# A change to a kernel

A Trainium2 kernel in raw Bass. Each change is traced through the code before it is run; then its result is given, and at the end why.

## The inputs

From the reference program:

~~~python
D_MODEL = 1024
BATCH = 1
SEQ = 256
DEPTH = 2
CTX_LEN = 256
GRID_W = 64
N_HEADS = 8
HEAD_DIM = 64
ATT_W = N_HEADS * HEAD_DIM
WIN_ROWS = 8
WIN_COLS = 16
HY_W = 512
HY_ORDER = 2
HY_SHORT = 3
HY_EMB = 33
HY_BANDS = (HY_EMB - 1) // 2
HY_FILT = 64
HY_DECAY_TARGET = 1e-2
HY_FAST_PCT = 0.3
HY_SLOW_PCT = 1.5
HY_MAX_DECAY = math.log(HY_DECAY_TARGET) / HY_FAST_PCT
HY_MIN_DECAY = math.log(HY_DECAY_TARGET) / HY_SLOW_PCT
HY_DECAY_SHIFT = 0.05
PROJ_W = 3 * ATT_W + 3 * HY_W + 2 * D_MODEL
D_FF = 2816
N_EXPERTS = 8
TOP_K = 2
N_DENSE = (DEPTH + 1) // 2
N_MOE = DEPTH // 2
N_MOD = 6
EPS = 1e-6
kernel_name = "hybrid_na_hyena_moe_dit_block"
_drawn_inputs = setup_inputs
def setup_inputs(seed: int = 0) -> dict:
    key = jax.random.key(seed)
    ks = jax.random.split(key, 32)
    f32 = jnp.float32
    def nrm(k, shape, s):
        return s * jax.random.normal(k, shape, f32)
    D = D_MODEL
    return {
        'x': nrm(ks[0], (BATCH, SEQ, D), 1.0),
        'c': nrm(ks[1], (BATCH, D), 1.0),
        'ctx': nrm(ks[2], (BATCH, CTX_LEN, D), 1.0),
        'c_ctx': nrm(ks[3], (D,), 1.0),
        'w_mod': nrm(ks[4], (DEPTH, D, N_MOD * D), 0.5 * D ** -0.5),
        'b_mod': nrm(ks[5], (DEPTH, N_MOD * D), 0.02),
        'norm1_g': 1.0 + nrm(ks[6], (DEPTH, D), 0.02),
        'norm2_g': 1.0 + nrm(ks[7], (DEPTH, D), 0.02),
        'w_in': nrm(ks[8], (DEPTH, D, PROJ_W), D ** -0.5),
        'rpb': nrm(ks[9], (DEPTH, N_HEADS, 2 * WIN_ROWS - 1, 2 * WIN_COLS - 1), 0.1),
        'hy_conv_w': nrm(ks[10], (DEPTH, HY_SHORT, 3 * HY_W), HY_SHORT ** -0.5),
        'hy_conv_b': nrm(ks[11], (DEPTH, 3 * HY_W), 0.02),
        'hy_w1': nrm(ks[12], (DEPTH, HY_EMB, HY_FILT), HY_EMB ** -0.5),
        'hy_b1': nrm(ks[13], (DEPTH, HY_FILT), 0.1),
        'hy_w2': nrm(ks[14], (DEPTH, HY_FILT, HY_FILT), HY_FILT ** -0.5),
        'hy_b2': nrm(ks[15], (DEPTH, HY_FILT), 0.1),
        'hy_w3': nrm(ks[16], (DEPTH, HY_FILT, HY_ORDER * HY_W), 0.05 * HY_FILT ** -0.5),
        'hy_freq': 1.0 + nrm(ks[17], (DEPTH, 2, HY_FILT), 0.02),
        'hy_bias': nrm(ks[18], (DEPTH, HY_ORDER, HY_W), 0.5),
        'w_pa': nrm(ks[19], (DEPTH, ATT_W, D), ATT_W ** -0.5),
        'w_pb': nrm(ks[20], (DEPTH, HY_W, D), HY_W ** -0.5),
        'w_o': nrm(ks[21], (DEPTH, D, D), D ** -0.5),
        'ffn_w1': nrm(ks[22], (N_DENSE, D, D_FF), D ** -0.5),
        'ffn_w3': nrm(ks[23], (N_DENSE, D, D_FF), D ** -0.5),
        'ffn_w2': nrm(ks[24], (N_DENSE, D_FF, D), D_FF ** -0.5),
        'moe_router': nrm(ks[25], (N_MOE, D, N_EXPERTS), D ** -0.5),
        'moe_w1': nrm(ks[26], (N_MOE, N_EXPERTS, D, D_FF), D ** -0.5),
        'moe_w3': nrm(ks[27], (N_MOE, N_EXPERTS, D, D_FF), D ** -0.5),
        'moe_w2': nrm(ks[28], (N_MOE, N_EXPERTS, D_FF, D), D_FF ** -0.5),
        'final_g': 1.0 + nrm(ks[29], (D,), 0.02),
    }
def setup_inputs(seed=0):
    import zlib
    import numpy as np
    out = dict(_drawn_inputs(seed))
    spreads = {}
    factors = {'norm1_g': 6.966,
     'norm2_g': 15.917,
     'rpb': 48.185,
     'hy_conv_b': 8.0,
     'hy_b1': 3.435,
     'hy_b2': 2.899,
     'hy_freq': 8.0,
     'final_g': 8.87}
    for name, (base, spread) in spreads.items():
        noise = np.random.default_rng([zlib.crc32(name.encode()), seed]).standard_normal(out[name].shape)
        drawn = base * np.exp(spread * noise) if base else spread * noise
        out[name] = __import__('jax').numpy.asarray(drawn.astype(out[name].dtype))
    for name, factor in factors.items():
        out[name] = (out[name] * factor).astype(out[name].dtype)
    return out
~~~

## The kernel

This version passes the check below. Parts that the changes do not touch are left out, as marked.

~~~python
import math
from contextlib import ExitStack
import numpy as np
import concourse.bass as bass
from concourse import mybir
F32 = mybir.dt.float32
R32 = mybir.dt.float32r
U32 = mybir.dt.uint32
ALU = mybir.AluOpType
ACT = mybir.ActivationFunctionType
AX = mybir.AxisListType.X
P = 128
D = 1024
DK = D // P
L = 256
TOK = 2 * L
# ... lines 17 to 19 left out
HEADS, HD = 8, 64
GRID, WIN = 64, 16
# ... lines 22 to 24 left out
NE = 8
BLK = 256
# ... lines 27 to 41 left out
N_SMALL = sum(c for _, c in SMALL)
POS_AT, FW1_AT, FW2_AT, FB_AT, N_MLP = 0, 256, 384, 448, 452
MOD_U, U_U, QKV_U, MERGE_U, WO_U, UP_U, DOWN_U = 24, 6, 6, 16, 4, 22, 16
MRING = 4
# ... lines 46 to 52 stand in the diff
N_MOD = 6
CHUNK_AT = (SCALE1, SHIFT1, GATE1, SHIFT2, SCALE2, GATE2)
MROWS, MROW_RING, BOTH_ROWS = 20, 3, 8
MROW_STEPS = [(v, h, s) for v in range(MROWS) for h in range(2) for s in range(v >= BOTH_ROWS, 2)]
MROW_LOADS = (0, 5, 7, 9, 12, 16)
CAP, GRP = 96, 32
PASSES = 3
ROUNDS = 3
FF_W = (256, 256, 192)
UNIT_KB = 8
# ... lines 63 to 68 stand in the diff
GATHER_STEPS = (4, 8, 8)
# ... lines 70 to 76 left out
def units_of(kind, r):
    return 3 if kind == "down" and r == 2 else 4
def rows_before(e):
# ... lines 80 to 85 stand in the diff
        stages = [("u", U_U), ("qkv", QKV_U), ("merge", MERGE_U), ("wo", WO_U)]
# ... lines 87 to 92 left out
def build(nc, t, out):
    base, n_units = unit_bases()
    top = ExitStack()
    with top:
        def sem(name):
            return top.enter_context(nc.semaphore(name))
        def sb(stack, name, shape, dt=F32):
            return stack.enter_context(nc.sbuf_tensor(name, shape, dt))
        with ExitStack() as instead_of_x:
            first_row = sb(instead_of_x, "token_rows_a", [P, 2, D])
            second_row = sb(instead_of_x, "token_rows_b", [P, 2, D])
# ... lines 104 to 108 left out
        X = sb(top, "x_residual", [P, DK, TOK])
# ... lines 110 to 124 left out
        router = part_of("moe_router", "p (k e) -> p k e", k=DK)
        ones = sb(top, "ones", [P, P])
# ... lines 127 to 129 left out
        mod = sb(top, "modulation", [P, 2 * MCH, 2])
        na1 = sb(top, "norm1_scale", [P, DK, 2])
        na2 = sb(top, "norm2_scale", [P, DK, 2])
# ... lines 133 to 137 left out
        PS = top.enter_context(nc.psum_tensor("psum", [P, 8, 512], F32))
        st = ExitStack()
        raw = sb(st, "raw_units", [P, 2, 2048])
        WH = sb(st, "units_hi", [P, 2, 2048], R32)
        WL = sb(st, "units_lo", [P, 2, 2048], R32)
        m1 = ExitStack()
        mring = sb(m1, "mod_units", [P, MRING, 2048])
# ... lines 145 to 150 left out
        def place(name, kb, shape, dt=F32):
            with ExitStack() as here:
                if kb:
                    sb(here, "gap_" + name, [P, int(kb * 256)])
                return sb(here, name, shape, dt)
# ... lines 156 to 160 left out
        UV = place("hyena_v", 27, [P, 4, TOK])
        UX = [place("hyena_x1", 35, [P, 4, TOK]), place("hyena_x2", 43, [P, 4, TOK])]
# ... lines 163 to 168 left out
        def mod_rows(l, i):
            return mrow if l or 2 <= i < LATE_TRIP else mrow0[:]
# ... lines 171 to 180 left out
        mslots = [place("mod0_units_a", 84, [P, 2048]), place("mod0_units_b", 92, [P, 2048]),
# ... lines 182 to 187 stand in the diff
        Y = place("product_spectrum", 59, [BINS, 3, HY_W])
# ... lines 189 to 202 left out
        OAH = place("att_out_hi", 8, [P, 4, TOK], R32)
        OAL = place("att_out_lo", 16, [P, 4, TOK], R32)
        MH = place("merged_hi", 51, [P, DK, TOK], R32)
        ML = place("merged_lo", 67, [P, DK, TOK], R32)
        part = place("hyena_part", 28, [P, DK, TOK])
        sgs = [place("sig_0", 83, [P, 2, TOK]), place("sig_1", 87, [P, 2, TOK])]
# ... lines 209 to 215 left out
        def at(name, kb, shape, dt=F32):
            with ExitStack() as here:
                if kb:
# ... lines 219 to 224 stand in the diff
        iot = at("iota", 124.5, [P, ROUNDS * CAP])
# ... lines 226 to 253 left out
        key = at("place_keys", 162.0, [P, NE])
# ... lines 255 to 262 left out
        router_n = at("router_scaled", 128.5, [P, DK, NE])
        router_s = at("router_shifted", 128.75, [P, DK, NE])
# ... lines 265 to 269 left out
        shift_sum = at("router_shift_sum", 129.3125, [P, NE])
# ... lines 271 to 281 left out
        unit_done = sem("unit_done")
        evac = sem("evac")
        dve_chain = sem("dve_chain")
        s_ready = sem("s_ready")
# ... lines 286 to 292 stand in the diff
        setup_done = sem("setup_done")
# ... lines 294 to 301 left out
        a_s, a_sc, a_ex, a_t, a_pt, a_o = (sem("a_" + s) for s in ("s", "sc", "ex", "t", "pt", "o"))
# ... lines 303 to 307 left out
        m_sig, m_sum, m_hi, m_lo = (sem("m_" + s) for s in ("sig", "sum", "hi", "lo"))
# ... lines 309 to 311 left out
        r_pe, r_mask, r_rank, r_ev, h_tr, h_ev, h_lo = (sem("r_" + s) for s in
            ("pe", "mask", "rank", "ev", "htr", "hev", "hlo"))
        r_top = sem("r_top")
        router_ready, shift_ready, tok_sq, tok_sum_ready, tok_root_ready, tok_ready = (sem("r_" + s) for s in
            ("scaled", "shift", "sq", "sum", "root", "scale"))
        flag_ready = sem("flag_ready")
# ... lines 318 to 324 stand in the diff
        x_pe, x_act, x_dve, gate_ready = (sem("x_" + s) for s in ("turned", "act", "dve", "gate_diag"))
# ... lines 326 to 328 left out
        t_sq, t_sum, t_bias, t_root = (sem("t_" + s) for s in ("sq", "sum", "bias", "root"))
# ... lines 330 to 336 stand in the diff
                return mslots_late[n][:]
            if n < MRING - 1:
                return mslots[n][:]
            return mslot1[:] if i == 1 else mslot2[:]
# ... lines 341 to 347 left out
        att_steps = [[(qc, h) for qc in range(2 * l, 4) for h in range(HEADS)] for l in range(2)]
# ... lines 349 to 382 left out
        def gather_evictions(i, j):
            kp = DK // GATHER_STEPS[i]
            to, of = gather_out(i, j)
# ... lines 386 to 403 stand in the diff
            rows = slice(GRP * q, GRP * (q + 1))
            if rounds(g, e) == 2:
                return PS[rows, 4 + rr, 0:BLK], q % 2, 2 * rr + q // 2, True
# ... lines 407 to 412 left out
        def _(sp):
            def load(u, s, dst, src):
                sp.dma_start(dst, src).then_inc(raw_in[s], 16)
            def free(u):
                if not isinstance(u, int) or u >= 2:
                    sp.wait_ge(lo_done, u - 1)
# ... lines 419 to 422 left out
            def mod_load(i, n):
                into = m0_in if i else m_in
                sp.dma_start(mslot(0, i, n), unit(t["w_mod"][0], MRING * CHUNK_AT[i] + n)).then_inc(into[n], 16)
            for l in range(2):
# ... lines 427 to 471 left out
                if l == 0:
# ... lines 473 to 476 left out
                    def down_loads(i):
                        for s in range(2):
                            free(b["down"] + 2 * i + s)
                            load(0, s, raw[:, s, 0:11 * P], unit(t["ffn_w2"], 2 * i + s))
                    with sp.Fori(0, DK) as i:
# ... lines 482 to 489 stand in the diff
                at_place_of = {0: None}
                for e, kind, r in SEQ:
                    if e not in at_place_of:
                        if e == 1 and g == 0:
                            sp.wait_ge(order_ready, 1)
                        at_place_of[e] = sp.value_load(order_i[0:1, e:e + 1], min_val=0, max_val=NE - 1)
# ... lines 496 to 515 stand in the diff
                experts(1)
                experts(2)
            for h in range(2):
                sp.wait_ge(o_ready, h + 1)
                sp.dma_start(out[0:P, h * 512:(h + 1) * 512], XT[:, 0, h * 512:(h + 1) * 512]).then_inc(out_done, 16)
            sp.wait_ge(out_done, 64)
        @block.gpsimd
        def _(pool):
            def load(dst, src, s):
                pool.dma_start(dst, src).then_inc(s, 16)
# ... lines 526 to 543 left out
            for l in range(2):
# ... lines 545 to 557 left out
                pool.wait_ge(unit_done, base[l]["u"] + 1 - l)
# ... lines 559 to 561 left out
                load(mask[:], t["mask"], bias_in)
# ... lines 563 to 568 stand in the diff
            pool.wait_ge(g_pe, GATHER_STEPS[0])
# ... lines 570 to 575 stand in the diff
                                            bass.IndirectOffsetOnAxis(ap=row_i[:, 2 * c + j:2 * c + j + 1], axis=0)).then_inc(row_in[c][j], 16)
        @block.scalar
        def _(act):
            A = nc.scalar.activation
            def hi(u, s, half, n=2048):
                act.wait_ge(raw_in[s], 16 * half + 16)
                if not isinstance(u, int) or u >= 2:
                    act.wait_ge(unit_done, u - 1)
                A(WH[:, s, 0:n], raw[:, s, 0:n], ACT.Copy).then_inc(hi_done, 1)
# ... lines 585 to 595 left out
            def norm_square(q, k):
# ... lines 597 to 601 left out
                slot = k % 2
# ... lines 603 to 632 left out
            for l in range(2):
# ... lines 634 to 760 left out
                for i in range(4):
# ... lines 762 to 766 left out
                        merge_hi(16)
# ... lines 768 to 778 stand in the diff
                    if l == 0 or n < 2:
# ... lines 780 to 806 left out
                else:
                    for part, pair, c, a, b_, to in ((0, 1, 0, 0, 512, 0), (0, 1, 1, 0, 512, 512), (1, 2, 0, 0, 256, 0), (1, 2, 1, 0, 256, 256), (2, 3, 0, 256, 512, 512), (2, 3, 1, 256, 512, 768)):
                        act.wait_ge(h_tr, 2 * pair + c + 1)
# ... lines 810 to 814 left out
                    A(tok_root[:], tok_sum[:], ACT.Sqrt, bias=eps[:, 0:1], scale=1.0 / D).then_inc(tok_root_ready, 1)
            def tokens_hi(hf):
                for c in range(2):
                    A(HTH[:, c, hf * 512:(hf + 1) * 512], PS[:, XTB[2 * hf + c], :], ACT.Identity,
                      scale=tok_scale[:, c:c + 1]).then_inc(h_ev, 1)
            act.wait_ge(tok_ready, 1)
            for hf in range(2):
# ... lines 822 to 829 stand in the diff
                def gathered(i):
# ... lines 831 to 835 left out
                def silu(e, r):
                    n = ROUNDS * (NE * g + e) + r
                    act.wait_ge(e_use, done_at(g, e, "up1", r))
                    if n:
                        act.wait_ge(e_mid, n)
                    A(sil[:, 0:rounds(g, e), 0:FF_W[r]], up_out(0, FF_W[r])[:, 0:rounds(g, e)], ACT.Silu).then_inc(e_silu, 1)
# ... lines 842 to 910 left out
        def _(dve):
            V_ = nc.vector
            TT, TS, STT = V_.tensor_tensor, V_.tensor_scalar, V_.scalar_tensor_tensor
# ... lines 914 to 944 left out
            def mod_out(l, i):
                dve.wait_ge(md_tr, trip(l, i) + 1)
                m = bass.ds(MCH * l + 2 * MRING * CHUNK_AT[i], 2 * MRING)
                turned = mod_turn_out(l, i).rearrange("p (j n x) -> p n j x", j=2, n=MRING)[:, :, :, 0:2]
                TT(mod[:, m, :].rearrange("p (n j) s -> p n j s", j=2), turned,
                   bmod[:, m].rearrange("p (n j) -> p n j", j=2).unsqueeze(3).to_broadcast([P, MRING, 2, 2]),
                   ALU.add).then_inc(md_out, 1)
# ... lines 952 to 1011 left out
            for l in range(2):
# ... lines 1013 to 1157 left out
                for m in range(len(steps) + 4):
# ... lines 1159 to 1183 left out
                    if m >= 4 and steps[m - 4][1] == HEADS - 1:
                        qc = steps[m - 4][0]
                        dve.wait_ge(a_hi, att_q + 1)
                        TT(OAL[:, :, qc * P:(qc + 1) * P], ON[:].rearrange("p (c q) -> p c q", c=4),
                           OAH[:, :, qc * P:(qc + 1) * P].bitcast(F32), ALU.subtract).then_inc(a_lo, 1)
                        att_q += 1
                    i, r = divmod(m, per_pair)
                    if r == 0 and 1 <= i <= 4:
                        dve.wait_ge(g_sig, 4 * l + i)
                        dve.wait_ge(unit_done, b["merge"] + 2 * i)
                        STT(part[:, 2 * i - 2:2 * i, c0:TOK], sq[:, :, c0:TOK], 1.0, att_proj(l), ALU.add, ALU.mult).then_inc(g_part, 1)
                        merge_lo(2 * i + 1)
                    if r == half_at and i < 4:
                        gate_lo(b["merge"] + 2 * i + 2, 7 * l + i + 1, 0)
                    if r == low_at and i < 4:
                        gate_lo(b["merge"] + 2 * i + 2, 7 * l + i + 1, 1)
# ... lines 1200 to 1206 stand in the diff
                    else:
# ... lines 1208 to 1220 stand in the diff
                    dve.wait_ge(unit_done, b["wo"] + n + 1)
                    for j in range(2):
                        for s in range(l, 2):
                            m = 2 * n + j
                            cols = slice(s * L, (s + 1) * L)
                            last = STT(X[:, m, cols], PS[:, 2 * (n % 2) + j, cols], mod[:, MCH * l + GATE1 * DK + m, s:s + 1],
                                       X[:, m, cols], ALU.mult, ALU.add)
# ... lines 1228 to 1238 stand in the diff
                    for credit in (up_mid, up_lo):
                        dve.nop().then_inc(credit, 1)
                    mod_row(0, LATE_TRIP)
                    with dve.Fori(0, NB) as i:
# ... lines 1243 to 1245 left out
                        dve.wait_ge(unit_done, b["up"] + 2 * i + 2)
# ... lines 1247 to 1251 left out
                    dve.wait_ge(md_out, MTRIPS)
                    dve.wait_ge(rows_ready, 1)
                    for m in range(DK):
# ... lines 1255 to 1260 left out
                        for s in range(2):
                            cols = slice(s * L, (s + 1) * L)
# ... lines 1263 to 1380 left out
            def experts(g):
# ... lines 1382 to 1457 left out
                def first_halves():
                    for c in range(2):
                        V_.tensor_copy(XT[:, c, 0:4 * P], PS[:, XTB[c], :]).then_inc(x_dve, 1)
                def gates_spread():
                    dve.wait_ge(x_pe, 2)
                    V_.tensor_copy(gate_rows[:, 4 * P:D], PS[:, 7, :]).then_inc(x_dve, 1)
                if g:
                    dve.wait_ge(e_use, N_EXPERT_UNITS * g)
                    dve.wait_ge(p_tr, 4 * g - 3)
                for i in range(NE // 2):
                    pair = [P, 2, 2, CAP]
                    TT(sel[:, :, 2 * i:2 * i + 2, :], iot[:, g * CAP:(g + 1) * CAP].unsqueeze(1).unsqueeze(1).to_broadcast(pair),
                       each_expert(rank_at[:, :, 2 * i:2 * i + 2], pair), ALU.is_equal).then_inc(p_sel, 1)
                    if i == 0:
                        if g == 0:
                            tokens_lo(1)
# ... lines 1474 to 1480 stand in the diff
                for e in range(NE):
# ... lines 1482 to 1527 left out
        def _(pe):
            MM, TR = nc.tensor.matmul, nc.tensor.transpose
            def mm3(o, wh, wl, xh, xl, first, last):
                MM(o, wh, xh, start=first, stop=False)
                MM(o, wh, xl, start=False, stop=False)
                return MM(o, wl, xh, start=False, stop=last)
            def ready(u):
                pe.wait_ge(lo_done, u + 1)
            def cols(s, k, j):
                a = k * BLK + j * P
                return slice(a, a + P)
            def features(s, banks, c0, xh, xl, ks=range(DK), wk=None):
                for j in range(2):
                    for n, k in enumerate(ks):
                        w = n if wk is None else wk + n
                        last = mm3(PS[:, banks + j, c0:TOK], WH[:, s, cols(s, w, j)], WL[:, s, cols(s, w, j)],
                                   xh[:, k, c0:TOK], xl[:, k, c0:TOK], n == 0, n == len(ks) - 1)
                return last
            def norm_sums(q, ks=range(DK)):
                c0 = norm_c0[q]
                for k in ks:
                    if k < pooled[q] - 1:
                        continue
                    if k == pooled[q] - 1:
                        pe.wait_ge(n_add, adds_before[q] + pooled[q] - 1)
                        MM(PS[:, 7, c0:TOK], ones[:], square_sum(q), start=True, stop=False).then_inc(n_pe, pooled[q])
                        continue
                    pe.wait_ge(n_sq, 8 * q + k + 1)
                    MM(PS[:, 7, c0:TOK], ones[:], sq[:, k % 2, c0:TOK], start=k == 0, stop=k == DK - 1).then_inc(n_pe, 1)
            def mod_units(l, i, first=0, end=MRING):
                if l or i:
                    pe.wait_ge(md_row, trip(l, i))
# ... lines 1560 to 1566 stand in the diff
                        pe.wait_ge(m_in[u], 16)
                    for k in range(2 * u, 2 * u + 2):
                        for n in range(MRING):
                            a = k % 2 * D + n * BLK
# ... lines 1571 to 1576 stand in the diff
                    pe.wait_ge(md_out, trip(l, i))
                for j in range(2):
                    last = TR(mod_turn_out(l, i)[:, j * P:(j + 1) * P], mod_rows(l, i)[:, j * P:(j + 1) * P], ident)
                last.then_inc(md_tr, 1)
# ... lines 1581 to 1611 left out
            def filter_spectra(l, first=0, end=8):
                for q in range(first, end):
                    bank = spectrum_bank(l, q)
# ... lines 1615 to 1664 left out
            for l in range(2):
# ... lines 1666 to 1824 left out
                for m in range(len(steps) + 3):
                    if l and m == 0:
                        scores(0)
                        pe.wait_ge(evac, evb[l]["merge"])
# ... lines 1829 to 1840 left out
                        att_q += 1
# ... lines 1842 to 1848 stand in the diff
                            pe.wait_ge(m_sig, 4 * l + i - 1)
                        for j in range(2):
# ... lines 1851 to 1867 stand in the diff
                        pe.wait_ge(tok_sq, 4)
                    for c in range(2):
# ... lines 1870 to 1881 stand in the diff
                    if n == 0:
                        for k in range(DK):
                            if k % 2 == 0:
                                pe.wait_ge(m_lo, 4 * l + 1 + k // 2)
# ... lines 1886 to 1896 stand in the diff
                                last = mm3(PS[:, 2 * (n % 2) + j, c0:TOK], WH[:, n % 2, cols(n % 2, k, j)], WL[:, n % 2, cols(n % 2, k, j)],
                                           MH[:, k, c0:TOK], ML[:, k, c0:TOK], k == 0, k == DK - 1)
                    last.then_inc(unit_done, 1)
# ... lines 1900 to 1906 stand in the diff
                if l == 0:
                    mod_units(0, LATE_TRIP)
                    ready(b["up"])
                    pe.wait_ge(evac, evb[0]["wo"] + WO_U)
                    streamed(1, 0).then_inc(unit_done, 1)
                    def up_second(i):
                        ready(b["up"] + 2 * i + 1)
                        pe.wait_ge(up_mid, i + 1)
                        features(1, 2, 0, HH, HL).then_inc(unit_done, 1)
# ... lines 1916 to 1923 left out
                    for m in range(DK):
                        pe.wait_ge(evac, evb[l]["down"] + m - 1)
                        for s in range(2):
# ... lines 1927 to 1934 left out
                            last.then_inc(unit_done, 1)
                            if s == 0 and m:
                                norm_sums(2, [m - 1])
# ... lines 1938 to 1950 stand in the diff
                def gather(i):
                    first, n = GATHERS[i][0], len(GATHERS[i])
                    kp, before = DK // GATHER_STEPS[i], gather_steps_before(g, i)
                    for j in range(GATHER_STEPS[i]):
# ... lines 1955 to 1962 stand in the diff
                            pe.wait_ge((g_act, g_dve)[j], before // 2)
# ... lines 1964 to 1967 left out
                        for kk in range(kp):
                            k = kp * j + kk
                            for h, src in enumerate((HTH, HTL)):
                                for c in range(2):
                                    ins = MM(PS[:, 6 + j % 2, kk * n * CAP:(kk + 1) * n * CAP], src[:, c, k * P:(k + 1) * P],
# ... lines 1973 to 1979 stand in the diff
                    if m:
                        pe.wait_ge(e_mid if kind == "up3" else e_silu, m)
                    if kind == "up1" and r == 0 and e in GATHER_AT:
                        pe.wait_ge(g_act, gather_steps_before(g, GATHER_AT[e] + 1) // 2)
                        pe.wait_ge(g_dve, gather_steps_before(g, GATHER_AT[e] + 1) // 2)
# ... lines 1985 to 1991 stand in the diff
                                o = part_out(bank, rr, w)
                                for q in range(4):
                                    ins = MM(o[GRP * q:GRP * (q + 1), :], G[:, k, at, GRP * rr:GRP * (rr + 1)], W[:, kk, q, :],
                                             start=k == 0 and rr % 2 == 0, stop=k == DK - 1, skip_group_check=True)
                        ins.then_inc(e_use, 1)
                def down(e, r):
# ... lines 1998 to 2000 left out
                    elif r == 0 and E:
                        pe.wait_ge(y_gated, 3 * scatters_before(g, e))
                    for u in range(units_of("down", r)):
# ... lines 2004 to 2010 stand in the diff
                                for q in range(4):
                                    o, s, c, first = down_part(g, e, rr, q)
                                    ins = MM(o, midT[:, k, GRP * s:GRP * (s + 1)], W[:, kk, c, :],
                                             start=r + k == 0 and first, stop=r == 2 and k == 5, skip_group_check=True)
                        ins.then_inc(e_use, 1)
                def last_down():
# ... lines 2017 to 2019 left out
                    for u in range(3):
                        for rr in range(R):
                            if rr == 0:
# ... lines 2023 to 2029 stand in the diff
                                    o, s, c, first = down_part(g, e, rr, q)
                                    ins = MM(o, midT[:, k, GRP * s:GRP * (s + 1)], W[:, kk, c, :],
                                             start=False, stop=k == 5, skip_group_check=True)
                            if rr == R - 1:
                                ins.then_inc(e_use, 1)
# ... lines 2035 to 2083 left out
                        ins.then_inc(p_tr, 1)
# ... lines 2085 to 2096 stand in the diff
                    if e:
# ... lines 2098 to 2124 left out
        self.eng, self.sem, self.n, self.i, self.per = eng, sem, 0, None, 0
# ... lines 2126 to 2130 left out
    def link(self, ins):
        ins.then_inc(self.sem, 1)
        self.n += 1
        self.eng.wait_ge(self.sem, self.n if self.i is None else self.n + self.per * self.i)
# ... lines 2135 to 2182 left out
        row, key = np.divmod(np.arange(6 * GRID), GRID)
# ... lines 2184 to 2237 left out
~~~

## The check

Each version is built for the chip and then run in the instruction-level simulator with its race detector on. The run must end, and the outputs must be finite and agree with the reference within bounds. A version can fail by a data race, a semaphore race, a deadlock, NaN or inf, wrong values, a read of memory that it has not written, or a refusal by the build. The simulator fills memory that was never written with NaN and refuses most reads of bytes that still belong to an earlier tile.

## Change 1, to the kernel above

~~~diff
--- before.py
+++ after.py
@@ -46,7 +46,6 @@
 MCH = 48
 MTRIPS = MOD_U // MRING
 MODB, MTB = 4, 5
-LATE_MOD_SLOT = 7
 LATE_TRIP = MTRIPS - 1
 QK_AT = [{0: (0,), 1: (1,), 2: (2,), 3: (3,)}, {0: (0, 1), 1: (2, 3)}]
 SHIFT1, SCALE1, GATE1, SHIFT2, SCALE2, GATE2 = range(6)
@@ -63,6 +62,7 @@
 SLOTS_KB = (48, 56, 64, 72, 80, 88, 96, 108, 116, 163, 171, 0, 8, 16)
 EARLY_SLOTS = 11
 RING = len(SLOTS_KB)
+EXTRA = 2
 SHORT = (1, 4, 7)
 LONG_FROM = len(SHORT)
 GATHERS = ((0, 1), (2, 3, 4), (5, 6, 7))
@@ -80,6 +80,15 @@
     return sum(CAP - GRP * (p in SHORT) for p in range(e))
 FIRST = {s_: sum(units_of(*q_[1:]) for q_ in SEQ[:i_]) for i_, s_ in enumerate(SEQ)}
 N_EXPERT_UNITS = sum(units_of(*q_[1:]) for q_ in SEQ)
+def slot_table():
+    last, used, table = [None] * (RING + EXTRA), [0] * (RING + EXTRA), []
+    for n in range(PASSES * N_EXPERT_UNITS):
+        open_ = range(RING + EXTRA if n < FIRST[7, "up1", 0] else RING)
+        s_ = min(open_, key=lambda i: (-1 if last[i] is None else last[i], i))
+        table.append((s_, last[s_], used[s_]))
+        last[s_], used[s_] = n, used[s_] + 1
+    return table
+UNIT_SLOT = slot_table()
 def unit_bases():
     base, n = [{}, {}], 0
     for l in range(2):
@@ -182,6 +191,7 @@
                   place("mod0_units_c", 51, [P, 2048])]
         mslot1, mslot2 = place("mod0_units_d", 27, [P, 2048]), place("mod0_units_e", 59, [P, 2048])
         mslots_late = [place(f"mod0_units_late{n}", kb, [P, 2048]) for n, kb in enumerate((0, 8, 16, 28))]
+        mslots_last = [place("mod1_units_a", 92, [P, 2048]), place("mod1_units_b", 44, [P, 2048])]
         VT = place("tokens_major", 51, [P, 2, HY_W])
         swapped = place("upper_bins_swapped", 55, [BINS, HY_W])
         odd = place("conv_odd", 57, [P, 4, P])
@@ -219,6 +229,7 @@
                     sb(here, "gap_" + name, [P, int(kb * 256)])
                 return sb(here, name, shape, dt)
         ering = [at(f"expert_units{n}", kb, [P, 2048]) for n, kb in enumerate(SLOTS_KB)]
+        ering += [row[:].rearrange("p c f -> p (c f)") for row in (first_row, second_row)]
         HTH = at("moe_h_tokens_hi", 32, [P, 2, D], R32)
         HTL = at("moe_h_tokens_lo", 40, [P, 2, D], R32)
         tri = at("before", 124, [P, P])
@@ -286,7 +297,6 @@
         m_in = [sem(f"m_in{n_}") for n_ in range(MRING)]
         m1_in = [sem(f"m1_in{n_}") for n_ in range(MROW_RING)]
         rows_in, rows_ready, md_use, md_rows = (sem("mod_" + s) for s in ("rows_in", "rows_ready", "rows_use", "rows_out"))
-        m2_in = [sem(f"m2_in{n_}") for n_ in range(MRING)]
         m0_in = [sem(f"m0_in{n_}") for n_ in range(MRING)]
         md_pe = sem("md_pe")
         md_row, md_tr, md_out = sem("md_row"), sem("md_turn"), sem("md_out")
@@ -318,7 +328,7 @@
         order_ready = sem("order_ready")
         r_cnt = sem("r_cnt")
         p_sel = sem("p_sel")
-        e_in = [sem(f"e_in{n}") for n in range(RING)]
+        e_in = [sem(f"e_in{n}") for n in range(RING + EXTRA)]
         e_use, e_silu, e_mid, e_t = (sem("e_" + s) for s in ("use", "silu", "mid", "turned"))
         z_d, e_y = sem("z_down"), sem("e_out")
         y_gated, y_high, y_low, sc_pe, sc_ev = (sem("scatter_" + s) for s in ("gated", "hi", "lo", "pe", "ev"))
@@ -330,7 +340,7 @@
         g_pe, g_act, g_dve = (sem("g_" + s) for s in ("pe", "act", "dve"))
         def mslot(l, i, n):
             if (l, i) == (1, MTRIPS - 1):
-                return ering[LATE_MOD_SLOT + n][:]
+                return mslots_last[n % 2][:]
             if l or i == 0:
                 return mring[:, n, :]
             if i == LATE_TRIP:
@@ -386,18 +396,26 @@
             for kk in range(kp):
                 k = kp * j + kk
                 yield to[:, kk], of[:, kk], na2[:, k, 1:2], mod[:, MCH + SHIFT2 * DK + k, 1:2]
+        def rows_loaded(slot):
+            return len(range(slot, MROWS, MROW_RING))
         def trip(l, i):
             return MTRIPS if l else i
         def mod_rows_out(l, i):
             return PS[:, 7 if (l, i) == (1, MTRIPS - 1) else MODB, 0:BLK]
         def mod_turn_out(l, i):
-            return PS[:, 3, 0:BLK] if (l, i) == (1, MTRIPS - 1) else PS[:, MTB, 0:BLK]
+            return PS[:, 6, 0:BLK] if (l, i) == (1, MTRIPS - 1) else PS[:, MTB, 0:BLK]
         def up_out(bank, w):
             return PS[:, bank:bank + 2, :].rearrange("p b (r f) -> p (b r) f", f=BLK)[:, 0:ROUNDS, 0:w]
         def att_gates(l):
             return PS[:, 0, :].rearrange("p (j t) -> p j t", j=2) if l else PS[:, 0:2, :]
         def att_proj(l):
             return PS[:, 1, :].rearrange("p (j t) -> p j t", j=2) if l else PS[:, 2:4, :]
+        def gate_out(l, i):
+            bank = 4 * (i % 2)
+            return PS[:, bank, :].rearrange("p (j t) -> p j t", j=2) if l else PS[:, bank:bank + 2, :]
+        def proj_out(l, i):
+            bank = 4 * (i % 2)
+            return PS[:, bank + 1, :].rearrange("p (j t) -> p j t", j=2) if l else PS[:, bank + 2:bank + 4, :]
         def score_bank(l, n):
             return (4, 5, 2, 3)[n % 4] if l else 4 + n % 2
         def down_part(g, e, rr, q):
@@ -482,8 +500,6 @@
                         down_loads(i)
             sp.wait_ge(unit_done, base[1]["wo"])
             sp.wait_ge(m_lo, 8)
-            for n in range(MRING):
-                sp.dma_start(mslot(1, MTRIPS - 1, n), t["w_mod"][1][MOD_U - MRING + n]).then_inc(m2_in[n], 16)
             def expert_unit(w, e, u):
                 return w[bass.ds(e, 1), u].rearrange("o p c -> (o p) c") if e is not None else w[0, u]
             def experts(g):
@@ -496,20 +512,21 @@
                     who = at_place_of[e]
                     for u in range(units_of(kind, r)):
                         n = unit_at(g, e, kind, r) + u
-                        if n >= RING:
-                            sp.wait_ge(e_use, n - RING + 1)
-                        elif n == LATE_MOD_SLOT:
-                            sp.wait_ge(md_pe, MOD_U + MRING)
+                        slot, earlier, _ = UNIT_SLOT[n]
+                        if earlier is not None:
+                            sp.wait_ge(e_use, earlier + 1)
+                        elif n == RING:
+                            sp.wait_ge(r_pe, 1)
                         elif n == EARLY_SLOTS:
                             sp.wait_ge(lo_done, n_units)
                             sp.wait_ge(unit_done, n_units)
                         if kind == "down":
-                            into, src = ering[n % RING][:], expert_unit(t["moe_w2"], who, 4 * r + u)
+                            into, src = ering[slot][:], expert_unit(t["moe_w2"], who, 4 * r + u)
                         elif r < 2:
-                            into, src = ering[n % RING][:], expert_unit(t["moe_" + kind], who, 4 * r + u)
+                            into, src = ering[slot][:], expert_unit(t["moe_" + kind], who, 4 * r + u)
                         else:
-                            into, src = ering[n % RING][:, 0:8 * FF_W[2]], expert_unit(t["moe_" + kind + "_rest"], who, u)
-                        sp.dma_start(into, src).then_inc(e_in[n % RING], 16)
+                            into, src = ering[slot][:, 0:8 * FF_W[2]], expert_unit(t["moe_" + kind + "_rest"], who, u)
+                        sp.dma_start(into, src).then_inc(e_in[slot], 16)
             experts(0)
             sp.wait_ge(flag_ready, 1)
             with sp.If(sp.value_load(overi[0:1, 0:1], min_val=0, max_val=1) == 1):
@@ -563,6 +580,14 @@
                 load(bias[:], t["rpb"][l], bias_in)
                 for k in range(1, pooled[2 * l + 1]):
                     square_add(2 * l + 1, k)
+            for n in range(MRING):
+                if n == 0:
+                    pool.wait_ge(a_s, sum(map(len, att_steps)))
+                elif n == 1:
+                    pool.wait_ge(a_o, sum(map(len, att_steps)) // 2)
+                else:
+                    pool.wait_ge(md_pe, MOD_U + n - 1)
+                load(mslot(1, MTRIPS - 1, n), t["w_mod"][1][MOD_U - MRING + n], m1_in[n % MROW_RING])
             pool.wait_ge(unit_done, base[1]["wo"])
             load(tri[:], t["tri"], bias_in)
             load(iot[:], t["iota"], bias_in)
@@ -570,6 +595,7 @@
             load(final_rows[:], t["final_rows"], final_in)
             pool.wait_ge(row_ready, 1)
             pool.wait_ge(rows_sent, 16 * (NE - 1))
+            pool.wait_ge(e_use, FIRST[7, "up1", 0])
             for j, to in enumerate((first_row, second_row)):
                 for c in range(2):
                     pool.indirect_dma_start(to[:, c, :], None, expert_rows,
@@ -768,11 +794,14 @@
                     act.wait_ge(unit_done, u + 1)
                     if i >= 2:
                         act.wait_ge(m_lo, 4 * l + i - 1)
-                    sg, bank = sgs[i % 2], 4 * (i % 2)
-                    A(sg[:, :, c0:TOK], PS[:, bank:bank + 2, c0:TOK] if i else att_gates(l), ACT.Tanh, scale=0.5).then_inc(m_sig, 1)
+                    sg = sgs[i % 2]
+                    A(sg[:, :, c0:TOK], gate_out(l, i), ACT.Tanh, scale=0.5).then_inc(m_sig, 1)
                     merge_hi(8 + 2 * i + 3)
                     act.wait_ge(m_sum, 4 * l + i + 1)
                     A(MH[:, 2 * i:2 * i + 2, c0:TOK], sg[:, :, c0:TOK], ACT.Identity, scale=0.5).then_inc(m_hi, 1)
+                if l:
+                    act.wait_ge(md_pe, MRING * MTRIPS + MRING)
+                    A(mod_rows(1, MTRIPS - 1), mod_rows_out(1, MTRIPS - 1), ACT.Copy).then_inc(md_row, 1)
                 act.wait_ge(n_lo, items_before[2 * l + 1])
                 root_table()
                 for n in range(WO_U):
@@ -822,8 +851,6 @@
                 tokens_hi(hf)
             for c in range(2):
                 A(XT[:, c, 512:D], PS[:, XTB[2 + c], :], ACT.Copy).then_inc(x_act, 1)
-            act.wait_ge(md_pe, MRING * MTRIPS + MRING)
-            A(mod_rows(1, MTRIPS - 1), mod_rows_out(1, MTRIPS - 1), ACT.Copy).then_inc(md_row, 1)
             act.wait_ge(r_top, 1)
             A(gt[:, :, 1:2], gt[:, :, 0:1], ACT.Exp).then_inc(r_ev, 1)
             def experts(g):
@@ -1200,7 +1227,7 @@
                 att_n += len(steps)
                 for i in range(4):
                     u = b["merge"] + 8 + 2 * i
-                    sg, bank = sgs[i % 2], 4 * (i % 2)
+                    sg = sgs[i % 2]
                     if i < 3:
                         gate_lo(u + 2, 7 * l + 5 + i, 0)
                         gate_lo(u + 2, 7 * l + 5 + i, 1)
@@ -1208,13 +1235,19 @@
                         merge_lo(16)
                     dve.wait_ge(m_sig, 4 * l + i + 1)
                     dve.wait_ge(unit_done, u + 2)
-                    link(STT(sg[:, :, c0:TOK], sg[:, :, c0:TOK], 1.0, PS[:, bank + 2:bank + 4, c0:TOK], ALU.add, ALU.mult))
+                    link(STT(sg[:, :, c0:TOK], sg[:, :, c0:TOK], 1.0, proj_out(l, i), ALU.add, ALU.mult))
                     TT(sg[:, :, c0:TOK], sg[:, :, c0:TOK], part[:, 2 * i:2 * i + 2, c0:TOK], ALU.add).then_inc(m_sum, 1)
                     merge_lo(8 + 2 * i + 3)
                     dve.wait_ge(m_hi, 4 * l + i + 1)
                     STT(ML[:, 2 * i:2 * i + 2, c0:TOK], sg[:, :, c0:TOK], 0.5, MH[:, 2 * i:2 * i + 2, c0:TOK].bitcast(F32),
                         ALU.mult, ALU.subtract).then_inc(m_lo, 1)
                 for n in range(WO_U):
+                    if l and n == 0:
+                        shift2 = mod[:, MCH + SHIFT2 * DK:MCH + (SHIFT2 + 1) * DK, 1]
+                        TT(router_n[:], router, na2[:, :, 1].unsqueeze(2).to_broadcast([P, DK, NE]), ALU.mult).then_inc(router_ready, 1)
+                        link(TT(router_s[:], router, shift2.unsqueeze(2).to_broadcast([P, DK, NE]), ALU.mult))
+                        V_.tensor_reduce(shift_sum[:], router_s[:].rearrange("p k e -> p e k"), AX, ALU.add).then_inc(router_ready, 1)
+                        mod_out(1, MTRIPS - 1)
                     if l and n == 2:
                         dve.wait_ge(shift_ready, 1)
                         V_.tensor_copy(logit_shift[:], PS[:, 7, 0:NE])
@@ -1228,11 +1261,6 @@
                     last.then_inc(evac, 1)
                     if l == 0 or n < 2:
                         lo(b["wo"] + n + 2, n % 2)
-                    if l and n == 0:
-                        shift2 = mod[:, MCH + SHIFT2 * DK:MCH + (SHIFT2 + 1) * DK, 1]
-                        TT(router_n[:], router, na2[:, :, 1].unsqueeze(2).to_broadcast([P, DK, NE]), ALU.mult).then_inc(router_ready, 1)
-                        link(TT(router_s[:], router, shift2.unsqueeze(2).to_broadcast([P, DK, NE]), ALU.mult))
-                        V_.tensor_reduce(shift_sum[:], router_s[:].rearrange("p k e -> p e k"), AX, ALU.add).then_inc(router_ready, 1)
                 if l == 0:
                     norm_reciprocal(1)
                     norm_lo(1, SHIFT2, na2, HH, HL)
@@ -1474,7 +1502,6 @@
                             expert_order()
                         gathered(0)
                         if g == 0:
-                            mod_out(1, MTRIPS - 1)
                             gate_weights()
                             overflow()
                             gate_spread()
@@ -1560,7 +1587,7 @@
                 rows = P // MRING
                 for u in range(first, end):
                     if l:
-                        pe.wait_ge(m2_in[u], 16)
+                        pe.wait_ge(m1_in[u % MROW_RING], 16 * (rows_loaded(u % MROW_RING) + 1 + u // MROW_RING))
                     elif i:
                         pe.wait_ge(m0_in[u], 16 * i)
                     else:
@@ -1571,6 +1598,9 @@
                             last = MM(mod_rows_out(l, i)[n * rows:(n + 1) * rows], svec[:, k, :],
                                       mslot(l, i, u)[:, a:a + BLK], start=k == 0, stop=k == DK - 1)
                     last.then_inc(md_pe, 1)
+            def keep_busy(bank, n):
+                for _ in range(n):
+                    MM(PS[:, bank, :], ones[:], ML[:, 4:6, L:TOK].bitcast(F32), start=True, stop=True)
             def mod_turn(l, i):
                 pe.wait_ge(md_row, trip(l, i) + 1)
                 if l or i:
@@ -1842,7 +1872,7 @@
                 att_n += len(steps)
                 pe.wait_ge(a_lo, att_q)
                 for i in range(4):
-                    u, bank = b["merge"] + 8 + 2 * i, 4 * (i % 2)
+                    u = b["merge"] + 8 + 2 * i
                     if i:
                         pe.wait_ge(half_lo, 7 * l + 4 + i)
                         if i >= 2:
@@ -1851,17 +1881,29 @@
                             if j:
                                 ready(u)
                             for k in range(DK):
-                                last = mm3(PS[:, bank + j, c0:TOK], WH[:, 0, cols(0, k, j)], WL[:, 0, cols(0, k, j)],
+                                last = mm3(gate_out(l, i)[:, j], WH[:, 0, cols(0, k, j)], WL[:, 0, cols(0, k, j)],
                                            HH[:, k, c0:TOK], HL[:, k, c0:TOK], k == 0, k == DK - 1)
                             if j == 0 and i < 3:
                                 last.then_inc(half_done, 1)
                         last.then_inc(unit_done, 1)
+                    if l and i in (1, 3):
+                        mod_units(1, MTRIPS - 1, i - 1, i + 1)
                     ready(u + 1)
                     if i == 0:
                         pe.wait_ge(g_part, 4 * l + 4)
                     if i >= 2:
                         pe.wait_ge(m_sum, 4 * l + i - 1)
-                    features(1, bank + 2, c0, OAH, OAL, range(4)).then_inc(unit_done, 1)
+                    for j in range(2):
+                        for k in range(4):
+                            last = mm3(proj_out(l, i)[:, j], WH[:, 1, cols(1, k, j)], WL[:, 1, cols(1, k, j)],
+                                       OAH[:, k, c0:TOK], OAL[:, k, c0:TOK], k == 0, k == 3)
+                    last.then_inc(unit_done, 1)
+                def router_products(tiles):
+                    for m in tiles:
+                        for c in range(2):
+                            last = MM(PS[:, 6, c * NE:(c + 1) * NE], X[:, m, L + c * P:L + (c + 1) * P], router_n[:, m, :],
+                                      start=m == 0 and c == 0, stop=m == DK - 1, skip_group_check=True)
+                    return last
                 def tokens_turn(pair):
                     pe.wait_ge(evac, evb[1]["wo"] + pair + 1)
                     if pair == WO_U - 1:
@@ -1870,12 +1912,10 @@
                         for m in (2 * pair, 2 * pair + 1):
                             last = TR(PS[:, XTB[2 * (m // 4) + c], m % 4 * P:(m % 4 + 1) * P], X[:, m, L + c * P:L + (c + 1) * P], ident)
                         last.then_inc(h_tr, 1)
-                    for m in (2 * pair, 2 * pair + 1):
-                        for c in range(2):
-                            last = MM(PS[:, 6, c * NE:(c + 1) * NE], X[:, m, L + c * P:L + (c + 1) * P], router_n[:, m, :],
-                                      start=m == 0 and c == 0, stop=m == DK - 1, skip_group_check=True)
-                    if pair == WO_U - 1:
-                        last.then_inc(r_pe, 1)
+                    if pair == 0:
+                        router_products(range(2))
+                    elif pair == WO_U - 1:
+                        router_products(range(4, DK)).then_inc(r_pe, 1)
                 for n in range(WO_U):
                     ready(b["wo"] + n)
                     pe.wait_ge(evac, evb[l]["wo"] + n - 1)
@@ -1886,11 +1926,14 @@
                             for j in range(2):
                                 last = mm3(PS[:, j, c0:TOK], WH[:, 0, cols(0, k, j)], WL[:, 0, cols(0, k, j)],
                                            MH[:, k, c0:TOK], ML[:, k, c0:TOK], k == 0, k == DK - 1)
+                            if l and k == DK - 1:
+                                mod_turn(1, MTRIPS - 1)
                     else:
                         for j in range(2):
                             if l and j:
                                 if n == 1:
                                     pe.wait_ge(router_ready, 2)
+                                    pe.wait_ge(md_out, MTRIPS + 1)
                                     MM(PS[:, 7, 0:NE], ones[:], shift_sum[:], start=True, stop=True).then_inc(shift_ready, 1)
                                 tokens_turn(n - 1)
                             for k in range(DK):
@@ -1900,7 +1943,7 @@
                     if n and l == 0:
                         norm_sums(1, (2 * n - 2, 2 * n - 1))
                 if l:
-                    mod_units(1, MTRIPS - 1, 0, 1)
+                    router_products(range(2, 4))
                     tokens_turn(WO_U - 1)
                 else:
                     norm_sums(1, (DK - 2, DK - 1))
@@ -1938,13 +1981,13 @@
                         if m == DK - 2:
                             pe.wait_ge(md_use, BOTH_ROWS)
                             filter_taps(1)
-            mod_units(1, MTRIPS - 1, 1, 3)
+            keep_busy(7, 2)
             pe.wait_ge(r_mask, 1)
             MM(PS[:, 2, 0:NE], ones[:], msk[:, 0, :], start=True, stop=False)
             MM(PS[:, 2, 0:NE], ones[:], msk[:, 1, :], start=False, stop=True).then_inc(r_cnt, 1)
             MM(PS[:, 3, 0:2 * NE], tri[:], msk[:].rearrange("p c e -> p (c e)"), start=True, stop=True)
             MM(PS[:, 3, NE:2 * NE], ones[:], msk[:, 0, :], start=False, stop=True, skip_group_check=True).then_inc(r_rank, 1)
-            mod_units(1, MTRIPS - 1, 3, 4)
+            keep_busy(7, 2)
             pe.wait_ge(h_ev, 2)
             pe.wait_ge(h_lo, 2)
             def experts(g):
@@ -1955,8 +1998,6 @@
                         if i == 0 and g == 0 and j == 2:
                             pe.wait_ge(h_ev, 4)
                             pe.wait_ge(h_lo, 4)
-                        if g == 0 and i == 0 and j == 1:
-                            pe.wait_ge(md_row, MTRIPS + 1)
                         if j >= 2:
                             pe.wait_ge((g_act, g_dve)[j % 2], (before + j) // 2)
                         elif before:
@@ -1973,7 +2014,8 @@
                                              sel[:, c, first:first + n, :], start=h + c == 0, stop=h + c == 2)
                         ins.then_inc(g_pe, 1)
                 def arrived(n):
-                    pe.wait_ge(e_in[n % RING], 16 * (n // RING + 1))
+                    slot, _, times = UNIT_SLOT[n]
+                    pe.wait_ge(e_in[slot], 16 * (times + 1))
                 def up(e, kind, r):
                     n, m = unit_at(g, e, kind, r), ROUNDS * (NE * g + e) + r
                     w, bank = FF_W[r], (0, 2)[kind == "up3"]
@@ -1985,7 +2027,7 @@
                     at = e - GATHERS[GATHER_OF[e]][0]
                     for u in range(4):
                         arrived(n + u)
-                        W = ering[(n + u) % RING][:, 0:8 * w].rearrange("p (k c f) -> p k c f", k=2, c=4)
+                        W = ering[UNIT_SLOT[n + u][0]][:, 0:8 * w].rearrange("p (k c f) -> p k c f", k=2, c=4)
                         for kk in range(2):
                             k = 2 * u + kk
                             for rr in range(rounds(g, e)):
@@ -2004,7 +2046,7 @@
                         arrived(n + u)
                         if u == 0:
                             pe.wait_ge(e_t, ROUNDS * E + r + 1)
-                        W = ering[(n + u) % RING][:].rearrange("p (k c f) -> p k c f", k=2, c=4)
+                        W = ering[UNIT_SLOT[n + u][0]][:].rearrange("p (k c f) -> p k c f", k=2, c=4)
                         for kk in range(2):
                             k = 2 * u + kk
                             for rr in range(rounds(g, e)):
@@ -2023,7 +2065,7 @@
                                 arrived(n + u)
                                 if u == 0:
                                     pe.wait_ge(e_t, ROUNDS * (E + 1))
-                            W = ering[(n + u) % RING][:].rearrange("p (k c f) -> p k c f", k=2, c=4)
+                            W = ering[UNIT_SLOT[n + u][0]][:].rearrange("p (k c f) -> p k c f", k=2, c=4)
                             for kk in range(2):
                                 k = 2 * u + kk
                                 for q in range(4):
@@ -2085,12 +2127,9 @@
                 pe.wait_ge(p_sel, NE // 2 * g + 1)
                 gather(0)
                 if g == 0:
-                    mod_turn(1, MTRIPS - 1)
                     pe.wait_ge(x_act, 2)
                 for e in range(NE):
                     up(e, "up1", 0)
-                    if g == 0 and e == 0:
-                        pe.wait_ge(md_out, MTRIPS + 1)
                     up(e, "up3", 0)
                     if g == 0 and e == 1:
                         gates_spread()
~~~

### Trace

1. Hunks in order.
- `LATE_MOD_SLOT` goes; `EXTRA = 2` and `UNIT_SLOT` give a 16-slot ring.
- `mslots_last` sit at 92 and 44 KiB via `place`; `ering` gains `first_row`, `second_row`.
- `m2_in` goes; `e_in` has 16 semaphores; `mslot(1, 5, n)` becomes `mslots_last[n % 2]`.
- `mod_turn_out(1, 5)` moves from bank 3 to bank 6; `rows_loaded`, `gate_out`, `proj_out` are new.
- SP: late mod loads removed, expert loads follow `UNIT_SLOT`.
- Pool: four late mod loads on `m1_in`, and a wait on `e_use` before the row gathers.
- ACT: Tanh reads `gate_out`; the bank 7 row copy moves before the wo stage.
- DVE: `proj_out`; router block and `mod_out(1, 5)` move to the top of `n == 0`.
- PE: `m1_in` waits, `keep_busy`, merge banks, earlier `mod_units` and `mod_turn`, `router_products`, slot lookups, `md_row` and `md_out` waits moved.

2. Ring. Units per expert are 12 + 12 + 11 = 35, so `N_EXPERT_UNITS` = 280. For n = 0..15 the slot is n with `earlier` None; n = 16 takes slot 0 and waits `e_use` ≥ 1; n = 100 takes slot 4 after unit 84. From `FIRST[7, "up1", 0]` on only slots 0..13 are open, least recently used first. `arrived` waits 16·(times + 1), one DMA in flight per slot. Are slots 14 and 15 free when pool gathers into them? `pool.wait_ge(e_use, FIRST[7, "up1", 0])` covers every unit below that index, which includes all their users. Their first fill waits `r_pe` ≥ 1 at n = 14. The two tiles are allocated in `instead_of_x`, closed before `X` is allocated; lines 104 to 108 decide which part of `X` they cover and are left out. `r_pe` follows the last `tokens_turn` and `router_products`, the last printed PE reads of `X`. The printed readers are closed.

3. Removed `md_pe` wait at n = 7 on SP. Slots 7..10 no longer hold mod units, so the wait has no object. Do the ring slots meet `mslots_last`? `sp.wait_ge(unit_done, base[1]["wo"])` passes only after the last merge unit, and PE issues `mod_units(1, 5, 2, 4)` before that unit's matmuls. The Trainium skill, "PSUM — Partial Sum Buffer", states that matmuls start and complete in program order. The reads are over before any expert load.

4. Pool loads. `MTRIPS` = 6, `MOD_U` = 24. Layer 0 gives `md_pe` 24, so units u = 0..3 raise it to 25..28, and ACT's `MRING * MTRIPS + MRING` = 28 agrees. Load n = 2 reuses slot 0 and waits 25; n = 3 reuses slot 1 and waits 26. PE runs u = 0, 1 at i = 1 and u = 2, 3 at i = 3, so no cycle forms. `rows_loaded` is 7, 7, 6. PE waits: u = 0, `m1_in[0]` ≥ 128; u = 1, `m1_in[1]` ≥ 128; u = 2, `m1_in[2]` ≥ 112; u = 3, `m1_in[0]` ≥ 144. Each is one DMA past the earlier total, and load 3 is issued only after `md_pe` 26, past the wait for 128. The row loads on `m1_in` are left out.

5. Space of `mslots_last`. Slot b covers 44..52 KiB if it is [P, 2048] fp32: 2048 × 4 B = 8 KiB per partition. Neighbours: `part` at 28, [P, 8, 512] fp32, 16 KiB, covers 28..44. `MH` at 51 covers 51..67. So slot b overlaps `MH` in 51..52 KiB. That is `MH[:, 0, 0:256]`, since row k = 0 is 512 × 4 B = 2 KiB and its first 256 columns are 1 KiB. Is that part live in layer 1? ACT writes `MH[:, 2*i:2*i+2, c0:TOK]` and PE reads `MH[:, k, c0:TOK]`. In layer 1 the printed loops run `s in range(l, 2)` and the views are [P, 2, 256], so c0 = 256: bytes 52..53 for k = 0. The overlap falls only on the unused half. Slot a covers 92..100; `sgs[1]` at 87 is 4 KiB and ends at 91. The attention tiles that `a_s` ≥ 48 and `a_o` ≥ 24 are meant to release are placed in lines left out.

6. Merge banks. Layer 0: `gate_out(0, 0)` is banks 0:2, equal to `att_gates(0)`, and the rest equal the old slices with c0 = 0. Layer 1: i = 0 gate bank 0 (equal to `att_gates(1)`), proj bank 1; i = 1 banks 4, 5; i = 2 banks 0, 1; i = 3 banks 4, 5. Two groups j now share a bank. The j = 1 `start` clears the bank's bits only after j = 0 has finished, and the data stays. Readers wait for the whole unit: ACT `unit_done` ≥ u + 1, DVE ≥ u + 2. Reuse at i ≥ 2 waits `m_sig` and `m_sum` of i − 2. Proj i = 0 overwrites `att_proj(1)` in bank 1 behind `g_part` ≥ 8. The wo unit n = 0 writes banks 0, 1 starting behind `m_lo` ≥ 5 only. Are the i = 2 readers of banks 0 and 1 done? `ready(b["wo"])` needs `lo_done` from `merge_lo(16)`, issued at i = 3 on DVE after its i = 2 work, which waited `m_sig` 7 and `m_hi` 7, the latter behind `m_sum` 7. That orders it, though the body of `merge_lo` is not printed. Banks 6 and 7 are free of merge traffic in layer 1.

7. Bank 7. The mod group accumulates from i = 1 to i = 3 with `start=k == 0`, one quadrant per n, and no other printed matmul writes bank 7 in between. ACT copies it at `md_pe` 28 and raises `md_row` to 7. PE's `mod_turn` waits `md_row` ≥ 7 at k = 7 of wo unit 0, ahead of the `shift_sum` matmul into bank 7. ACT reaches the copy after `m_hi` 8, needing nothing from wo.

8. Bank 6. `mod_turn` writes it; `mod_out` waits `md_tr` ≥ 7 and raises `md_out` to 7; PE waits 7 before `tokens_turn(0)` starts the router group there. Is there a cycle? PE at k = 6 needs `m_lo` 8, which DVE gives before the router block. One detail: `last` for `unit_done` stays the mm3 matmul, because `mod_turn` has its own local `last`; the attachment after the transposes is issued is only an attachment to an earlier instruction. DVE then waits `unit_done` for wo 0, already met. `mod_out` now writes `CHUNK_AT[5]` = GATE2 columns, disjoint from the GATE1 and SHIFT2 reads next to it.

9. Router products. Tiles 0, 1 at pair 0; tiles 2, 3 after the loop; 4..7 at pair 3. Tiles 2, 3 need `evac` ≥ wo + 2, already waited in `tokens_turn(1)`. Only m = 0, c = 0 has `start`; c = 1 finds clear bits and overwrites. All eight tiles are summed. The moved router block reads `na2` and `mod`; its preceding neighbour is now the `ML` write, and DVE has passed the whole attention stage since; the `na2` writer is left out.

10. `keep_busy`. Output is `PS[:, 7, :]`, 512 columns; the moving operand is [P, 2, 256] fp32 against fp32 `ones`, 512 elements. `ML[:, 4:6, 256:512]` was written by DVE at i = 2. `ML` covers 67..83, rows 4:6 are 75..79 KiB in `place` terms. Ring slot 3 at 72 KiB in `at` terms is being refilled early, yet the wo matmuls still read `ML` and `MH` then, so the two offsets must have different bases: `place` sits above `raw`, `WH`, `WL` (48 KiB, reused by late slots at 0, 8, 16 and `HTH` at 32). Rows 4:6 then lie at 123..127 in `at` terms plus any tile left out. `tri` at 124 and `iot` at 124.5 are loaded behind `unit_done` ≥ wo, during the wo reads of `ML`, so they cannot lie on `ML` in the passing code; the true base differs and cannot be formed. Slots 9, 10 at 163, 171 and early slots up to 124 are bound by the same argument. A tile written only after wo could still overlap; nothing printed shows one.

11. Correction to step 10's base: with early slots at 48..104 and 108..124 live beside `MH` and `ML`, `place` must start well above 48, so 123..127 is not the address. Bank 7 under `keep_busy`: DVE's `logit_shift` copy at n = 2 precedes the `evac` increments PE waited for. The same bank was written at these two points by the old `mod_units`, and the later `gates_spread` writer follows in PE order.

12. Weighing. No printed line gives a certain fault. The riskiest accesses are the `keep_busy` read of `ML` after wo and the pool loads into `mslots_last`, closed by the `a_s`, `a_o` and `md_pe` waits as far as printed. The fill of slots 14, 15 is closed by `sp.wait_ge(r_pe, 1)`. The forecast is a pass, with a data race as the likeliest alternative.

Verdict before the run: it passes the check (chance of passing: 66 in 100).

### Result

The version passed the check.

## Why change 1 passed

A near version read memory that it had not written, or went out of bounds:

~~~text
RuntimeError: Attempt to read data for sbuf tensor merged_lo (id: 142) accessed memory that's potentially conflicting with
  - scores (line 109, 
~~~

From that version to this one:

~~~diff
--- before.py
+++ after.py
@@ -1601,5 +1601,5 @@
             def keep_busy(bank, n):
                 for _ in range(n):
-                    MM(PS[:, bank, :], ones[:], ML[:, 4, :].bitcast(F32), start=True, stop=True)
+                    MM(PS[:, bank, :], ones[:], ML[:, 4:6, L:TOK].bitcast(F32), start=True, stop=True)
             def mod_turn(l, i):
                 pe.wait_ge(md_row, trip(l, i) + 1)
~~~

The weakest new access is the operand of `keep_busy`, which reads `merged_lo` after the wo stage. The deciding rule is the check's, and the message reports a case of it: most reads of bytes that still belong to an earlier tile are refused, this matmul operand's among them.

In layer 1 DVE writes only `ML[:, 2 * i:2 * i + 2, c0:TOK]`, and `c0` is `L`, as the [P, 2, 256] views of `gate_out` require. The near version read `ML[:, 4, :]`, all 512 columns. Columns 0..255 of row 4 get no write under the name `ML` in layer 1. `ML` is placed at 67, and each row is 2 KiB, so that half row is 75..76 KiB. The message names `merged_lo` against `scores`; likely `scores` took those bytes during layer 1's attention, after layer 0 had written them. Its placement is not printed.

The passing line reads `ML[:, 4:6, L:TOK]`: 2 × 256 = 512 columns, matching bank 7, all written at i = 2. PE waited for that write through `pe.wait_ge(m_lo, 4 * l + 1 + k // 2)`, value 7 at k = 4. The wo matmuls read the same half, `ML[:, k, c0:TOK]`.

On a chip the near version's stale read would likely only feed a filler result: not run.

The trace in hindsight. Step 10 decided it: the operand is the half that DVE wrote at i = 2. It did not state that columns 0..255 would be refused; step 5 derived c0 = 256.

Step 10's "123..127" rested on a guessed base, withdrawn at that step's end and in step 11. The guess counted only `raw`, `WH` and `WL`, and lines between these and `place` are left out. Step 11's "`place` must start well above 48" follows if both offsets count from one origin, since the early slots are filled while `MH` and `ML` are still read; the base itself rests on left-out lines. Step 5's neighbours missed `hyena_x2`, placed at 43 and ending at 51, across slot b. Steps 2, 4, 5, 6 and 9 rested on left-out lines.

Step 11's "the same bank was written at these two points" is true of the write to bank 7; it does not bear on the read of `ML`.

The pass settles, for the simulator's run only, the doubts on slots 14 and 15, `mslots_last` and a later tile overlapping `ML`.

To carry over. When a change adds a filler matmul or any new read of a tile whose bytes are shared with other tiles, compare its slice with the slice last written under that name in the current layer, column range included.
